# A change to a kernel

A Trainium2 kernel in raw Bass. Each change is traced through the code before it is run; then its result is given, and at the end why.

## The inputs

From the reference program:

~~~python
D_MODEL = 1024
BATCH = 1
SEQ = 512
DEPTH = 1
CHUNK = 64
Q_BLOCK = 128
FOX_HEADS = 8
FOX_HEAD_DIM = 64
FOX_WIDTH = FOX_HEADS * FOX_HEAD_DIM
DIFF_HEADS = 4
DIFF_HEAD_DIM = 64
DIFF_V_DIM = 2 * DIFF_HEAD_DIM
DIFF_WIDTH = DIFF_HEADS * DIFF_V_DIM
N_BRANCH = 2
IN_COLS = 3 * FOX_WIDTH + FOX_HEADS + 3 * DIFF_WIDTH + N_BRANCH * D_MODEL
N_GROUPS = 4
EXPERTS_PER_GROUP = 8
N_EXPERTS = N_GROUPS * EXPERTS_PER_GROUP
TOP_K_EXPERT = 2
D_EXPERT = D_MODEL // 2
MOE_BLOCK = 128
EPS = 1e-6
MIX_WIDTH = D_MODEL
NSA_WIDTH = MIX_WIDTH // 2
NSA_HEAD_DIM = 64
NSA_HEADS = NSA_WIDTH // NSA_HEAD_DIM
NSA_KV_HEADS = 2
NSA_GROUP = NSA_HEADS // NSA_KV_HEADS
NSA_KV_WIDTH = NSA_KV_HEADS * NSA_HEAD_DIM
CMP_STRIDE = 16
CMP_BLOCK = 2 * CMP_STRIDE
CMP_HIDDEN = 4 * NSA_HEAD_DIM
SEL_BLOCK = 64
N_SELECT = 16
WINDOW = 512
FORCED_SCORE = 1.0e4
MLSTM_WIDTH = MIX_WIDTH - NSA_WIDTH
MLSTM_HEADS = 4
MLSTM_V_DIM = MLSTM_WIDTH // MLSTM_HEADS
MLSTM_QK_DIM = MLSTM_V_DIM // 2
def setup_inputs(seed=0):
    out = dict(first_inputs(seed))
    for name, value in second_inputs(seed + 1).items():
        if name != "x":
            out[name + "_2"] = value
    return out
def setup_inputs(seed=0):
    import zlib
    import numpy as np
    out = dict(_drawn_inputs(seed))
    spreads = {}
    factors = {'lam_q1': 8.0,
     'g_subln': 2.99,
     'b_group': 6.534,
     'b_expert': 4.48,
     'g_final': 3.643,
     'cmp_pos_k_2': 64.0,
     'cmp_pos_v_2': 7.589,
     'conv_b_2': 6.98,
     'mlstm_norm_2': 3.799,
     'mix_norm_post_2': 3.595,
     'xattn_norm_pre_2': 4.37,
     'mem_norm_2': 2.757,
     'xattn_norm_post_2': 16.22,
     'ffn_norm_pre_2': 12.398,
     'ffn_norm_post_2': 24.637}
    for name, (base, spread) in spreads.items():
        noise = np.random.default_rng([zlib.crc32(name.encode()), seed]).standard_normal(out[name].shape)
        drawn = base * np.exp(spread * noise) if base else spread * noise
        out[name] = __import__('jax').numpy.asarray(drawn.astype(out[name].dtype))
    for name, factor in factors.items():
        out[name] = (out[name] * factor).astype(out[name].dtype)
    return out
~~~

## The kernel

This version passes the check below. Parts that the changes do not touch are left out, as marked.

~~~python
from contextlib import ExitStack
from itertools import chain
import numpy as np
import concourse.bass as bass
from concourse import mybir
F32 = mybir.dt.float32
FR = mybir.dt.float32r
U32 = mybir.dt.uint32
ALU = mybir.AluOpType
ACT = mybir.ActivationFunctionType
AX = mybir.AxisListType.X
NEG = -1.0e30
EPS = 1e-6
LAM_INIT = 0.8 - 0.6
CAP = 64
# ... lines 16 to 81 left out
def build(nc, io):
    with ExitStack() as ctx:
        S = Signals(nc, ctx)
# ... lines 85 to 194 left out
        after = {n: moe_end + i for i, n in enumerate(("mk0", "nq", "cs", "mk1", "mqk", "ck", "wn", "mv", "cv"))}
# ... lines 196 to 298 left out
        post_small = {n: (small(8), small(4), small(4)) for n in ("mix_post", "x_post", "ffn_post")}
# ... lines 300 to 425 left out
        yffn = thirds(Sf[:, 4096 - 4096 * last_buffer:8192 - 4096 * last_buffer], 4)
# ... lines 427 to 429 left out
        def program(live):
# ... lines 431 to 699 left out
            def ve_gain(nm, t, half):
                a, _ = PCOL[nm]
                gain = par[:, a + 4 * half:a + 4 * half + 4].rearrange("p (k o) -> p k o", o=1)\
# ... lines 703 to 705 left out
                ve.tensor_tensor(thirds(gained(nm, t, half), 4), thirds(bank("norm", nm, t, half)[:, :], 4), gain,
# ... lines 707 to 833 left out
            def ve_head(h, key, what, gain):
# ... lines 835 to 842 left out
                elif what == "times":
                    for w in ve_at(("headspread", key, h)):
                        ve.wait_ge(*w)
                    vstep(ve.scalar_tensor_tensor(o2, bank("head spread", key, h)[:, :], gain, o2, ALU.mult, ALU.mult),
# ... lines 847 to 1456 left out
            def ve_wo():
                walk_T(ve_lead, "wo0", lambda t: ve_add_wo(0, t))
                gain = Pm("g_moe").rearrange("p (k o) -> p k o", o=1).broadcast_to([128, 8, 36])
# ... lines 1460 to 1470 left out
                ve.tensor_tensor(thirds(w36p, 8)[:, :, 0:36], thirds(w36, 8), gain, ALU.mult).then_inc(
# ... lines 1472 to 1712 left out
            def x_ve_rows(b, sig, after):
# ... lines 1714 to 1719 left out
                for half in range(2):
                    gain = par[:, ga + 4 * half:ga + 4 * half + 4].rearrange("p (k o) -> p k o", o=1)\
# ... lines 1722 to 1724 left out
                    ve.tensor_tensor(xt[:, 4 * half:4 * half + 4, :], thirds(bank("xt", b, half)[:, 0:4 * CAP], 4),
                                     gain, ALU.mult).then_inc(
# ... lines 1727 to 1801 left out
            def ve_first_rows(e):
                for half in range(2):
                    ks = slice(4 * half, 4 * half + 4)
                    gain = gain_moe[:, ks].rearrange("p (k o) -> p k o", o=1).broadcast_to([128, 4, CAP])
                    for w in ve_at(("ert", 0, half, e), ("gain_moe",)):
                        ve.wait_ge(*w)
                    ve.tensor_tensor(XTF[:, ks, e, :], thirds(bank("ert", 0, half, e)[:, 0:4 * CAP], 4),
                                     gain, ALU.mult).then_inc(
# ... lines 1810 to 1819 left out
            def ve_rows(m):
                for half in range(2):
                    ks = slice(4 * half, 4 * half + 4)
                    gain = gain_moe[:, ks].rearrange("p (k o) -> p k o", o=1).broadcast_to([128, 4, 2 * CAP])
                    for w in ve_at(("ert", m, half), ("gain_moe",), *([("up", 2 * m - 1, 1)] if m else [])):
                        ve.wait_ge(*w)
                    ve.tensor_tensor(XTF[:, ks, :, :].rearrange("p k m n -> p k (m n)"),
                                     thirds(bank("ert", m, half)[:, :], 4), gain, ALU.mult).then_inc(
# ... lines 1828 to 1990 left out
            def ve_memory_gain():
                for t in range(2):
                    for half in range(2):
                        a = PCOL["mem"][0] + 4 * half
                        gain = par[:, a:a + 4].rearrange("p (k o) -> p k o", o=1).broadcast_to([128, 4, 128])
                        for w in ve_at(("turned", "mem", t, half)):
                            ve.wait_ge(*w)
                        ve.tensor_tensor(memT[:, 4 * half:4 * half + 4, 128 * t:128 * t + 128],
                                         thirds(bank("norm", "mem", t, half)[:, :], 4), gain, ALU.mult).then_inc(
# ... lines 2000 to 2031 left out
            def se_experts():
                for b in range(33):
# ... lines 2034 to 2041 left out
                    if b == 31:
                        for w in se_at(("entry used", entry_of(29, 2))):
                            se.wait_ge(*w)
                        se.dma_start(gfin, io["g_final"].partition_broadcast(128)).then_inc(
                            *se_done("final gain", ("gfin",), by=16))
# ... lines 2047 to 2909 left out
            def sp_gain(nm, after):
                for w in sp_at(*after):
                    sp.wait_ge(*w)
                sp.dma_start(gpost, io[nm].partition_broadcast(128)).then_inc(
                    *sp_done("row gains", ("gain", nm), by=16))
# ... lines 2915 to 2918 left out
            def ve_rows_gain(job, nm, half, t):
                c = slice(512 * half, 512 * half + 512)
                for w in ve_at(("psq", nm, 4 * half + t), ("gain", nm)):
# ... lines 2922 to 2924 left out
            def se_rows_square(job, nm, half, t):
                sq, _, _ = post_small[nm]
                m = 4 * half + t
                for w in se_at(("prod", f"{job}{half}", t), *([("psq", nm, m - 2)] if m > 1 else [])):
                    se.wait_ge(*w)
                se.activation(scr[t % 2], bank(f"{job}{half}", t)[:, :], ACT.Square, accum_out=sq[:, m:m + 1]).then_inc(
                    *se_done("squares", ("psq", nm, m), ("free", f"{job}{half}", t)))
# ... lines 2932 to 2941 left out
            def ve_begin(nm):
                sq, ss, rs = post_small[nm]
                for w in ve_at(("psq", nm, 7)):
# ... lines 2945 to 2959 left out
            def ve_tile_bias(nm, a, b):
                sq, bias, _ = post_small[nm]
                for w in ve_at(*[("psq", nm, t) for t in range(a, b)]):
# ... lines 2963 to 2965 left out
            def se_post_root(nm, t):
                sq, bias, rs = post_small[nm]
                for w in se_at(("psq", nm, 4 + t), ("pbias", nm, t)):
# ... lines 2969 to 2971 left out
            def ve_tile_finish(nm, y, t):
                _, _, rs = post_small[nm]
                for w in ve_at(("proot", nm, t)):
                    ve.wait_ge(*w)
                vstep(ve.reciprocal(rs[:, t:t + 1], rs[:, t:t + 1]))
                ve_finish(nm, y, t)
# ... lines 2978 to 3058 left out
            def ve_cross():
                def gain(t):
                    ve_rows_gain("wout", "mix_post", 1, t)
                def finish(t):
                    ve_tile_finish("mix_post", ypost, t)
                gain(0)
                gain(1)
# ... lines 3066 to 3070 left out
                gain(2)
                ve_lead_to(jobs["xkv2"][1])
                gain(3)
# ... lines 3074 to 3233 left out
            def pe_xo():
# ... lines 3235 to 3237 left out
                pe_entry("ffn_pre", "fg0", H2, (1, 2), stage="ffn in")
            def ve_xo():
# ... lines 3240 to 3248 left out
                def gain(t):
                    ve_rows_gain("xo", "x_post", 1, t)
                def finish(t):
                    ve_tile_finish("x_post", ypost, t)
                gain(0)
                gain(1)
# ... lines 3255 to 3263 left out
                gain(2)
                gain(3)
# ... lines 3266 to 3273 left out
                S.close("ve", "ffn in")
            def se_xo():
# ... lines 3276 to 3301 left out
                se_tile_high("ffn_pre", H2, 0)
                se_tile_high("ffn_pre", H2, 1)
                se_lead(jobs["fg0"][0])
                root2(2)
                root2(3)
                scale(2)
                scale(3)
                for t in (2, 3):
                    se_tile_high("ffn_pre", H2, t)
                S.close("se", "ffn in")
            def ge_xo():
                for c in (1, 3, 5, 7):
                    ge_low(OT3[:, c, :], Hh[:, c, :], Hl[:, c, :], "xo", c)
                for t in range(4):
                    ge_norm("ffn_pre", H2, "flip", t)
                S.close("ge", "ffn in")
            def ff_cols(c):
                return 512 if c < 5 else 256
            def ff_rows(c):
                return 4 if c < 5 else 2
            def split_a(c):
                return [a[:, 0:512 * ff_rows(c)].rearrange("p (k n) -> p k n", k=ff_rows(c)) for a in AS[c % 2]]
            def sp_ffn():
                for w in sp_at(*S.ends("ffn in")):
                    sp.wait_ge(*w)
                sp.dma_start(gffn, io["ffn_post"].partition_broadcast(128)).then_inc(
                    *sp_done("feed-forward gains", ("gain", "ffn_post"), by=16))
                for c in range(6):
                    sp_used_jobs(f"fg{c}", f"fu{c}")
                for c in range(6):
                    sp_used_jobs(f"fd{c}")
                for t in range(4):
                    for w in sp_at(("xplus", "ffn_post", t)):
                        sp.wait_ge(*w)
                    sp.dma_start(io["out"][128 * t:128 * t + 128, :], X3[:, t, :]).then_inc(
                        *sp_done(f"output tile {t}", ("stored out", t), by=16))
                for w in sp_at(*[("stored out", t) for t in range(4)], ("vd",),
                               *STORED):
                    sp.wait_ge(*w)
            def pe_ffn():
                for c in range(6):
                    if c:
                        pe_F(f"fg{c}", H2, 8)
                    pe_F(f"fu{c}", H2, 8)
                S.close("pe", "up")
                for t in range(4):
                    for half in range(2):
                        take("ffn", t, half, hold=True)
                for c in range(6):
                    ah, al = split_a(c)
                    for m, p in enumerate(jobs[f"fd{c}"]):
                        wh, wl = piece(p)
                        for w in pe_at(("low", p), ("a low", c)):
                            te.wait_ge(*w)
                        for t in range(4):
                            ts = slice(128 * t, 128 * t + 128)
                            for half in range(2):
                                hs = slice(512 * half, 512 * half + 512)
                                for k in range(2):
                                    it = mm3(bank("ffn", t, half)[:, :], (ah[:, 2 * m + k, ts], al[:, 2 * m + k, ts]),
                                             (wh[:, k, hs], wl[:, k, hs]), c == m == k == 0, c == 5 and k == 1)
                                if c == 5:
                                    it.then_inc(*pe_done("products", ("ffn", t, half)))
                        if c < 5:
                            it.then_inc(*pe_done("products", ("piece used", p), ("a used", c)))
            def ve_ffn():
                for w in ve_at(*S.ends("ffn in")):
                    ve.wait_ge(*w)
                for c in range(6):
                    def times(m):
                        d = aT[:, 4 * c + m, :]
                        for w in ve_at(("silu", c, m), ("prod", f"fu{c}", m)):
                            ve.wait_ge(*w)
                        ve.tensor_tensor(d, d, bank(f"fu{c}", m)[:, :], ALU.mult).then_inc(
                            *ve_done("gated", ("a", c, m), ("free", f"fu{c}", m)))
                    walk_F(ve_lead, f"fg{c}", ff_cols(c), lambda m: None)
                    walk_F(ve_lead, f"fu{c}", ff_cols(c), times)
                for c in range(6):
                    for p in jobs[f"fd{c}"]:
                        ve_lead(p)
# ... lines 3382 to 3395 stand in the diff
                    n = ff_rows(c)
                    for w in se_at(*(S.ends("up") if c else []), *[("a", c, m) for m in range(n)],
                                   *([("a used", c - 2)] if c > 1 else [])):
                        se.wait_ge(*w)
                    se.copy(split_a(c)[0], aT[:, 4 * c:4 * c + n, :]).then_inc(*se_done("tokens high", ("a high", c)))
                for w in se_at(*S.ends("ffn in")):
                    se.wait_ge(*w)
                for c in range(6):
                    def gate(m):
                        for w in se_at(("prod", f"fg{c}", m)):
                            se.wait_ge(*w)
                        se.activation(aT[:, 4 * c + m, :], bank(f"fg{c}", m)[:, :], ACT.Silu).then_inc(
                            *se_done("gates", ("silu", c, m), ("free", f"fg{c}", m)))
                    walk_F(se_lead, f"fg{c}", ff_cols(c), gate)
                    if c == 5:
                        high(0)
                    walk_F(se_lead, f"fu{c}", ff_cols(c), lambda m: None)
                for c in range(6):
                    if c:
                        high(c)
                    for p in jobs[f"fd{c}"]:
                        se_lead(p)
                sq, _, _ = post_small["ffn_post"]
                for t in range(4):
                    for half in range(2):
                        m = 4 * half + t
                        for w in se_at(("ffn", t, half), *([("psq", "ffn_post", m - 1)] if t else [])):
                            se.wait_ge(*w)
                        se.activation(halves[half][:, 0:512], bank("ffn", t, half)[:, :], ACT.Square,
                                      accum_out=sq[:, m:m + 1]).then_inc(*se_done("squares", ("psq", "ffn_post", m)))
                    se_post_root("ffn_post", t)
            def ge_ffn():
                for c in range(6):
                    n = ff_rows(c)
                    hi, lo = split_a(c)
                    for w in ge_at(("a high", c)):
                        ge.wait_ge(*w)
                    ge.tensor_tensor(lo, aT[:, 4 * c:4 * c + n, :], hi.bitcast(F32), ALU.subtract).then_inc(
                        *ge_done("tokens low by pool", ("a low", c)))
            def tensor(_):
                pe_start()
                pe_project_diff()
                pe_diff()
                pe_fox()
                pe_gates()
                pe_wo()
                pe_router()
                pe_experts()
                pe_extra()
                pe_combine()
                pe_project_nsa()
                pe_nsa()
                pe_ml()
                pe_wout()
                pe_cross()
                pe_xa()
                pe_xo()
                pe_ffn()
            def vector(_):
                ve_start()
                ve_project_diff()
                ve_diff()
                ve_fox()
                ve_gates()
                ve_wo()
                ve_router()
                ve_experts()
                ve_extra()
                ve_combine()
                ve_project_nsa()
                ve_nsa()
                ve_ml()
                ve_wout()
                ve_cross()
                ve_xa()
                ve_xo()
                ve_ffn()
            def scalar(_):
                se_start()
                se_project_diff()
# ... lines 3476 to 3521 left out
        S.table, S.live = S.fresh, True
# ... lines 3523 to 3567 left out
def host_arrays(inp):
# ... lines 3569 to 3582 left out
    a = {
# ... lines 3584 to 3597 left out
        "ffn_post": g["ffn_norm_post_2"][0],
# ... lines 3599 to 3615 left out
~~~

## The check

Each version is built for the chip and then run in the instruction-level simulator with its race detector on. The run must end, and the outputs must be finite and agree with the reference within bounds. A version can fail by a data race, a semaphore race, a deadlock, NaN or inf, wrong values, a read of memory that it has not written, or a refusal by the build. The simulator fills memory that was never written with NaN and refuses most reads of bytes that still belong to an earlier tile.

## Change 1, to the kernel above

~~~diff
--- before.py
+++ after.py
@@ -3382,14 +3382,14 @@
                 for t in range(4):
                     for half in range(2):
                         hs = slice(512 * half, 512 * half + 512)
-                        for w in ve_at(("psq", "ffn_post", 4 * half + t), ("gain", "ffn_post")):
+                        for w in ve_at(("ffn", t, half), ("gain", "ffn_post")):
                             ve.wait_ge(*w)
                         ve.tensor_tensor(yffn[:, t, hs], bank("ffn", t, half)[:, :], gffn[:, hs], ALU.mult).then_inc(
                             *ve_done("rows times gains", ("y", "ffn_post", t, half)))
                         if half == 0:
                             ve_tile_bias("ffn_post", t, t + 1)
-                    if t:
-                        ve_tile_finish("ffn_post", yffn, t - 1)
+                            if t:
+                                ve_tile_finish("ffn_post", yffn, t - 1)
                 ve_tile_finish("ffn_post", yffn, 3)
             def se_ffn():
                 def high(c):
~~~

### Trace

1. Hunk, first line: the vector wait before the `yffn` multiply changes from `("psq", "ffn_post", 4 * half + t)`, signalled by scalar, to `("ffn", t, half)`, signalled by the tensor engine. It touches PSUM `bank("ffn", t, half)`, `gffn` and `yffn`. Second part: `ve_tile_finish("ffn_post", yffn, t - 1)` moves from after half 1 of trip t into `if half == 0:`, after `ve_tile_bias`. No shape, index or allocation changes.

2. Is the new wait name defined? `pe_ffn` has `it.then_inc(*pe_done("products", ("ffn", t, half)))` when c is 5. `ff_rows(5)` is 2, so chunk 5 has two 128-row blocks, covered by k = 0 and 1 in one piece; the signal follows the last `mm3`, on its final instruction. `se_ffn` already waits on the same name. The data in the bank are complete when the multiply starts. The signal is carried by the matmul itself, as the Trainium skill's PSUM page asks.

3. Could moving the finish close a cycle? Trip t=0: multiply half 0, `ve_tile_bias(…, 0, 1)` waiting `("psq", …, 0)`, no finish, multiply half 1. Trip t=1: multiply half 0, bias waiting psq 1, then the finish of tile 0 waiting `("proot", …, 0)`. Scalar gives psq 0 (t=0, half 0), psq 4 (half 1), then `se_post_root("ffn_post", 0)`, which waits psq 4 and pbias 0. Vector issued pbias 0 in trip 0. Scalar's next work for t=1 waits `("ffn", 1, half)` and `("psq", …, m - 1)`, both from scalar or the tensor engine. Middle trip t=2: the finish of tile 1 needs proot 1, which needs psq 5 and pbias 1, both before it. Last trip t=3: the finish of tile 2 comes before multiply half 1, and the last line finishes tile 3. Scalar waits for nothing from the multiplies or the moved finish, and the pbias that each root needs is issued before the finish that waits for that root, so no cycle arises.

4. Does the moved finish read unwritten `yffn`? At t=1 it takes tile 0, whose halves 0 and 1 were both multiplied in trip 0. At t=3 it takes tile 2, likewise complete. `rs[:, t:t+1]` comes from scalar, under `proot`. The body of `ve_finish` is left out, but its inputs from the multiplies precede it in program order as before, with one multiply (half 1 of trip t) no longer between. If `ve_finish` waits on the signal `("y", …)`, that signal comes from an earlier instruction.

5. Is `yffn` written earlier than some reader of those bytes allows? It lies in the `Sf` half selected by `4096 - 4096 * last_buffer`. The old psq wait followed scalar's own `("ffn", t, half)` wait, so the tensor-engine order carried by the new wait is the same. Scalar's Square writes `halves[half][:, 0:512]`; where that lies is left out, so nothing is concluded from it.

6. What else did the psq wait order? Scalar runs `se.activation(halves[half][:, 0:512], bank("ffn", t, half)[:, :], ACT.Square, …)` on the whole 128-partition, 512-column fp32 bank (2 KiB). The vector multiply reads the same `bank("ffn", t, half)[:, :]`. Before, vector began only after Square's completion signal. Now t=0, half 0: both wait on the same increment `("ffn", 0, 0)`, plus vector's `("gain", "ffn_post")`, whose load was issued at the start of the stage. After that increment neither waits for the other.

7. Do two readers of one bank matter? Neither writes, so the values are not in dispute by address. The Trainium skill's PSUM page says otherwise for the hardware: ScalarE and VectorE in the same bank and 32-partition quadrant at once raise `PSUM_COLLISION`, reads against reads included, and colliding reads return wrong data. Both reads cover all four quadrants and 512 columns, long instructions released by one increment, so they overlap.

8. Is some other line ordering them? In half 0, `ve_tile_bias` waits psq t only after the multiply was issued. Half 1 at t=0: vector waits `("ffn", 0, 1)` after the bias waited psq 0, and scalar starts Square of (0,1) at about the same time. For t=1, half 1, vector has waited proot 0 and psq 1, while Square of (1,1) is the next scalar work; again no order. `ve_rows_gain` and `se_rows_square` elsewhere do keep the psq order.

9. Weighing: no cycle, no unwritten read and no illegal operand show. The first fault met is at (0,0): scalar and vector access one PSUM bank with nothing ordering them, on every schedule. The doubt is whether the detector counts two reads; the forecast is that it reports a PSUM bank conflict there.

Verdict before the run: it fails with a data race (chance of passing: 30 in 100).

### Result

The version failed with a data race.

~~~text
PsumBankConflict: PSUM bank conflict (core 0): DVE READ(ps5) and the earlier Activation READ(ps5) both use PSUM bank 5, partitions 0-31, and nothing orders them: the earlier instruction is Activation instruction #851 and engine DVE is only synchronized with Activation instructions through #850.
Prior Instruction I-17222 : ACT Activation wait:S[products]>=210 out=[dt.float32@junkf_set:[[2048, 128], [1, 512]], dt.float32@sm_set+96:[[128, 128], [1, 1]]] in=[dt.float32@ps5_set:[[512, 128], [1, 512]], 0, 1, 0] func=ActivationFunctionType.Square  update:S[squares]++1
Current Instruction I-15327 : DVE TensorTensor wait:S[feed-forward_gains]>=16 out=[dt.float32@splitf_set:[[8192, 128], [1, 512]]] in=[dt.float32@ps5_set:[[512, 128], [1, 512]], dt.float32@arenaf_set+15360:[[16448, 128], [1, 512]]] op=AluOpType.mult  update:S[rows_times_gains]++1
~~~

## Trying a fix

Steps 6 to 9 found it. The ACT Square #851 (`products>=210`) and the DVE multiply both read `ps5`; DVE is synchronized with Activation only through #850. The multiply must again wait for its own `psq`; the moved `ve_tile_finish` is not the fault and stays.

~~~diff
--- before.py
+++ after.py
@@ -3383,5 +3383,5 @@
                     for half in range(2):
                         hs = slice(512 * half, 512 * half + 512)
-                        for w in ve_at(("ffn", t, half), ("gain", "ffn_post")):
+                        for w in ve_at(("psq", "ffn_post", 4 * half + t), ("gain", "ffn_post")):
                             ve.wait_ge(*w)
                         ve.tensor_tensor(yffn[:, t, hs], bank("ffn", t, half)[:, :], gffn[:, hs], ALU.mult).then_inc(
~~~

Each multiply now starts after the Square of its bank, for all eight pairs, and that Square had waited for the products. The new mixture could deadlock: the finish of tile t - 1 waits for its root, which needs psq 3 + t and pbias t - 1, both reached in trip t - 1. Scalar waits for no later multiply. Only the left-out body of `ve_finish` leaves doubt, and the unchanged last call already follows a multiply directly. Chance of passing: 95 in 100.

The patched version passed the check.

The run confirms that the check passes with the restored wait and the moved finish together, on all eight multiplies; a chip was not tried. The patch cures the fault: scalar reads each bank first and vector after it. It gives up the overlap of a multiply with the Square of its own bank, which was the first part of the change. The forecast's remark on `ve_finish` concerns a left-out body. Its last call follows a multiply directly only since change 1; in the kernel before it, the finish of tile 2 stood between the two, so that call was no earlier evidence.

## Why change 1 failed

The deciding rule is in the message: two engines must not use one bank and quadrant with nothing ordering them, two reads included; the PSUM page of the Trainium skill says that they must not use it at once, two reads included. Before the change, `("psq", "ffn_post", 4 * half + t)` kept the pair apart, because Square increments it on completion. The page measured `PSUM_COLLISION` and wrong data for a ScalarE read with a VectorE read, so a chip would risk both whenever the two overlap.

The trace in hindsight. Steps 6 and 7 decided it. Step 7's "so they overlap" goes further than the code, which shows only that nothing orders them. Step 2's "in one piece" rests on `jobs["fd5"]`, which is left out, and step 4 on the left-out body of `ve_finish`.

The result settles step 9's doubt: the detector does count two reads. The patched version keeps the moved finish and passed, which supports steps 3 and 4 in the simulator. The message places the Square's output in junkf, which step 5 left open, and the multiply's output in splitf.

To carry over. When a wait on another engine's result is replaced by a wait on that engine's own input, check whether the old wait also kept two engines, even two readers, out of one PSUM bank and quadrant.
